# A change to a kernel

A Trainium2 kernel in Tile. Each change is traced through the code before it is run; then its result is given, and at the end why.

## The inputs

From the reference program:

~~~python
D_MODEL = 1024
BATCH = 1
SEQ = 512
DEPTH = 1
DEC_BATCH = 1
DEC_SEQ = 1024
PAST_LEN = 128
MLA_HEADS = 8
QK_NOPE = 128
QK_ROPE = 64
QK_HEAD = QK_NOPE + QK_ROPE
V_HEAD = 128
Q_LORA = 384
KV_LORA = 256
MLA_WIDTH = MLA_HEADS * V_HEAD
ROPE_THETA = 10000.0
Q_BLOCK = 128
SSM_EXPAND = 2
SSM_INNER = SSM_EXPAND * D_MODEL
SSM_HEADDIM = 64
SSM_HEADS = SSM_INNER // SSM_HEADDIM
SSM_GROUPS = 4
SSM_STATE = 128
SSM_CONV_DIM = SSM_INNER + 2 * SSM_GROUPS * SSM_STATE
CONV_WIDTH = 5
CHUNK = 128
EPS = 1e-6
IN_SIZES = (Q_LORA, KV_LORA, QK_ROPE, MLA_WIDTH,
            SSM_INNER, SSM_CONV_DIM, SSM_HEADS, SSM_HEADS,
            D_MODEL, D_MODEL)
N_IN = Q_LORA + KV_LORA + QK_ROPE + MLA_WIDTH + SSM_INNER + SSM_CONV_DIM + 2 * SSM_HEADS + 2 * D_MODEL
kernel_name = 'hybrid_mla_ssd_gated_encoder'
~~~

The reference program's inputs, by name, type and shape:

~~~text
x_prompt: float32 [1, 512, 1024]
x_sample: float32 [1, 1024, 1024]
c_prompt: float32 [1, 1024]
c_sample: float32 [1, 1024]
norm_g: float32 [1, 1024]
w_ada: float32 [1, 1024, 3072]
b_ada: float32 [1, 3072]
w_in: float32 [1, 1024, 8960]
q_a_norm: float32 [1, 384]
w_q_up: float32 [1, 384, 1536]
kv_a_norm: float32 [1, 256]
w_kv_up: float32 [1, 256, 2048]
q_norm: float32 [1, 192]
k_norm: float32 [1, 192]
w_proj_a: float32 [1, 1024, 1024]
conv_w: float32 [1, 5, 3072]
conv_b: float32 [1, 3072]
dt_bias_f: float32 [1, 32]
dt_bias_b: float32 [1, 32]
a_log_f: float32 [1, 32]
a_log_b: float32 [1, 32]
d_f: float32 [1, 32]
d_b: float32 [1, 32]
ssm_norm: float32 [1, 2048]
w_proj_b: float32 [1, 2048, 1024]
w_out: float32 [1, 1024, 1024]
~~~

## The kernel

This version passes the check below. Parts that the changes do not touch are left out, as marked.

~~~python
from itertools import chain
import numpy as np
import concourse.bass as bass
import concourse.tile as tile
from concourse import bacc as _bacc, mybir
from concourse.bass_utils import run_bass_kernel_spmd
F32 = mybir.dt.float32
F32R = mybir.dt.float32r
U8 = mybir.dt.uint8
AF = mybir.ActivationFunctionType
ALU = mybir.AluOpType
AX = mybir.AxisListType
PSUM = bass.MemoryType.PSUM
DRAM = bass.MemoryType.DRAM
P = 128
T = 1536
W = 512
NW = 3
DM = 1024
KD = 8
H = 8
NOPE = 128
ROPE = 64
QH = 192
G = 4
E = 8
HH = 2
PPB = 10
RP = 0
RM0, RM1 = 0.45, 0.45
LAG = 1
SBB = 2
GI = 2
STG, KRB = 3, 2
ASC = 0.85
PHB = 3
VLAG = 2
ABB = 4
HLEAD = 3
SLAG = 0
XPB = 1
T1B = 1
TMPB = 1
STB = 1
MODV = ["ABABABAB"] * 3
NV = (0, 1)
ORDER = "l0 n0 l1 n1 a0 l2 m00 m10 a1 n2 m01 m11 m20 m21"
POOLSUB = ()
HEAD = 0
PEND = 0
NSTEP = 2
EBB = 2
WV = "SAV"
SB0 = 1
XDP = (0, 0, 0, 0, 0)
COFF = 3
DOFF = 3
TH0, LT0, AL0 = 4, 3, 2
KSB, GTB = 2, 1
NCH = 12
EPS = 1e-6
SEQS = ((0, 512), (512, 1024))
COLS = {}
_off = 0
for _n, _c in (("norm_g", 8), ("b_ada", 24), ("q_a", 3), ("kv_a", 2), ("conv_b", 24), ("conv_w", 120),
               ("ssm_norm", 16), ("d_f", 16), ("d_b", 16), ("qn", 1), ("kn", 1)):
    COLS[_n] = (_off, _c)
    _off += _c
NCOLS = _off
BLK_KRDT = 5
BLK_GATE = 6
BLK_Z = 14
BLK_XS = 30
BLK_B = 46
BLK_C = 50
BLK_GA = 54
BLK_GB = 62
NBLK = 70
def _body(nc, tc, A, O):
    V, S, GP, PE = nc.vector, nc.scalar, nc.gpsimd, nc.tensor
    pools = []
    def pool(name, bufs=1, space=None, side="left"):
        cm = tc.tile_pool(name=name, bufs=bufs, side=side) if space is None else tc.tile_pool(name=name, bufs=bufs, space=space)
        p = cm.__enter__()
        pools.append((name, cm))
        return p
    def close(*names):
        for name in names:
            i = max(i for i, (n, _) in enumerate(pools) if n == name)
            pools.pop(i)[1].__exit__(None, None, None)
    def r32(ap):
        return ap.bitcast(F32)
    def sub(out, a, b):
        V.tensor_tensor(out, a, b, op=ALU.subtract)
    def mm3(out, ah, al, bh, bl, first, last):
        PE.matmul(out, lhsT=ah, rhs=bh, start=first, stop=False)
        PE.matmul(out, lhsT=ah, rhs=bl, start=False, stop=False)
        PE.matmul(out, lhsT=al, rhs=bh, start=False, stop=last)
    def rstd(out, ss, n):
        S.activation(out, ss, AF.Ln, bias=epsc, scale=1.0 / n)
        S.activation(out, out, AF.Exp, scale=-0.5)
    const = pool("const")
    dram = pool("dram", space=DRAM)
    cols = const.tile([P, NCOLS], F32, name="cols")
    nc.sync.dma_start(out=cols, in_=A["cols"])
    rows = const.tile([P, 256], F32, name="rows")
    nc.sync.dma_start(out=rows, in_=A["rows"].partition_broadcast(P))
    cmat = const.tile([P, 5, P], F32, name="cmat")
    nc.sync.dma_start(out=cmat, in_=A["cmat"])
    maskb = const.tile([P, P], U8, name="maskb")
    ident, triF, triB, selL, selF = (cmat[:, i, :] for i in range(5))
    V.tensor_scalar(maskb, triF, -1.0, 1.0, op0=ALU.mult, op1=ALU.add)
    ones = const.tile([P, P], F32, name="ones")
    V.memset(ones, 1.0)
    epsc = const.tile([P, 1], F32, name="epsc")
    V.memset(epsc, EPS)
    half = const.tile([P, 8], F32, name="half")
    V.memset(half, -0.5)
    def col(name, i=0, n=1):
        o = COLS[name][0] + i
        return cols[:, o:o + n]
    cT = const.tile([P, KD, 2], F32, name="cT")
    nc.sync.dma_start(out=cT, in_=A["cT"])
    sc = const.tile([P, KD, 2], F32, name="sc")
    V.tensor_scalar(cT, cT, 0.5, None, op0=ALU.mult)
    S.activation(sc, cT, AF.Tanh)
    V.scalar_tensor_tensor(sc, sc, 1.0, cT, op0=ALU.add, op1=ALU.mult)
    cwh = const.tile([P, 144], F32, name="cwh")
    V.tensor_scalar(cwh, cols[:, COLS["conv_b"][0]:COLS["conv_b"][0] + 144], 0.5, None, op0=ALU.mult)
    dsum = const.tile([P, 16], F32, name="dsum")
    V.tensor_tensor(dsum, col("d_f", 0, 16), col("d_b", 0, 16), op=ALU.add)
    gqk = const.tile([P, 1], F32, name="gqk")
    V.tensor_tensor(gqk, col("qn"), col("kn"), op=ALU.mult)
    mod = const.tile([P, 2, KD, 2], F32, name="mod")
    gate = const.tile([P, KD, 2], F32, name="gate")
    qcT = [[dram.tile([P, W], F32, name=f"qcT{i}_{w}") for w in range(NW)] for i in range(5)]
    qnT = [[dram.tile([P, W], F32, name=f"qnT{i}_{w}") for w in range(NW)] for i in range(5)]
    krD = dram.tile([P, NCH, ROPE], F32, name="krD")
    sgA = [[dram.tile([P, W], F32, name=f"sgA{i}_{w}") for w in range(NW)] for i in range(8)]
    tga = [[dram.tile([P, W], F32, name=f"tga{i}_{w}") for w in range(NW)] for i in range(8)]
    tgb = [[dram.tile([P, W], F32, name=f"tgb{i}_{w}") for w in range(NW)] for i in range(8)]
    rsD = [[dram.tile([W], F32, name=f"rsD{i}_{w}") for w in range(NW)] for i in range(8)]
    aT = [[dram.tile([P, W], F32, name=f"aT{i}_{w}") for w in range(NW)] for i in range(8)]
    yT = [[dram.tile([P, W], F32, name=f"yT{i}_{w}") for w in range(NW)] for i in range(16)]
    arD = [dram.tile([64, P], F32, name=f"arD{c}") for c in range(NCH)]
    dtD = dram.tile([P, 4, 2, G, NCH * E], F32, name="dtD")
    xbD = [[dram.tile([P, W + P], F32, name=f"xbD{g}_{c}") for c in range(NCH)] for g in range(G)]
    sbD = [[dram.tile([P, W], F32, name=f"sbD{g}_{c}") for c in range(NCH)] for g in range(G)]
    scH = const.tile([P, KD, 2], F32R, name="scH")
    scL = const.tile([P, KD, 2], F32R, name="scL")
    V.tensor_copy(scH, sc)
    sub(scL, sc, r32(scH))
    hp = pool("hT")
    hH = [hp.tile([P, KD, W], F32R, name=f"hH{w}") for w in range(NW)]
    hL = [hp.tile([P, KD, W], F32R, name=f"hL{w}") for w in range(NW)]
    wp = pool("wp")
    mmp = pool("mmp", bufs=3, space=PSUM)
    smp = pool("smp", bufs=3, space=PSUM)
    p0 = pool("p0")
    xts = []
    def load_x(w):
        xt = p0.tile([P, KD, W], F32, name="xt", bufs=3)
        for q in range(2):
            nc.sync.dma_start(out=xt[:, 4 * q:4 * q + 4, :], in_=A["xT"][w, :, 4 * q:4 * q + 4, :])
        xts.append(xt)
    def norm_x(w):
        xt = xts[w]
        ss = p0.tile([P, W], F32, name="ss", bufs=2)
        eng = V if w in NV else GP
        for k in range(KD):
            if k == 0:
                S.activation(ss, xt[:, k, :], AF.Square)
            else:
                sq = p0.tile([P, W], F32, name="sq", bufs=3)
                S.activation(sq, xt[:, k, :], AF.Square)
                eng.tensor_tensor(ss, ss, sq, op=ALU.add)
        ps = smp.tile([P, W], F32, name="sm")
        PE.matmul(ps, lhsT=ones, rhs=ss, start=True, stop=True)
        rs = p0.tile([P, W], F32, name="rs", bufs=1)
        rstd(rs, ps, DM)
        V.tensor_tensor(xt, xt, rs.unsqueeze(1).broadcast_to([P, KD, W]), op=ALU.mult)
    def ada(hf):
        pss = [mmp.tile([2, W], F32, name="mm") for _ in range(2)]
        for k in range(KD):
            for j in range(2):
                o = (8 * j + 4 * hf) * P
                wa = p0.tile([P, W], F32, name="wa", bufs=8)
                nc.sync.dma_start(out=wa, in_=A["w_ada"][k, :, o:o + W])
                PE.matmul(pss[j], lhsT=sc[:, k, :], rhs=wa, start=k == 0, stop=k == KD - 1)
        pt = smp.tile([P, 2, 4, 2], F32, name="sm")
        for j in range(2):
            row = p0.tile([P, W], F32, name="row", bufs=2)
            S.copy(row[:2], pss[j])
            for m in range(4):
                PE.transpose(out=pt[:, j, m, :], in_=row[:2, m * P:(m + 1) * P], identity=ident[:2, :2])
        kk = slice(4 * hf, 4 * hf + 4)
        b4 = lambda name, i: col(name, i + 4 * hf, 4).unsqueeze(2).broadcast_to([P, 4, 2])
        V.tensor_tensor(mod[:, 1, kk], pt[:, 1], b4("b_ada", 8), op=ALU.add)
        V.scalar_tensor_tensor(mod[:, 1, kk], mod[:, 1, kk], 1.0, b4("norm_g", 0), op0=ALU.add, op1=ALU.mult)
        V.tensor_tensor(mod[:, 0, kk], pt[:, 0], b4("b_ada", 0), op=ALU.add)
    def modulate(w, hf):
        xt = xts[w]
        s = 0 if w == 0 else 1
        for k in range(4 * hf, 4 * hf + 4):
            if MODV[w][k] == "A":
                S.activation(xt[:, k, :], xt[:, k, :], AF.Identity, bias=mod[:, 0, k, s:s + 1], scale=mod[:, 1, k, s:s + 1])
                V.tensor_copy(hH[w][:, k, :], xt[:, k, :])
            else:
                V.tensor_scalar(xt[:, k, :], xt[:, k, :], mod[:, 1, k, s:s + 1], mod[:, 0, k, s:s + 1], op0=ALU.mult, op1=ALU.add)
                S.copy(hH[w][:, k, :], xt[:, k, :])
            (GP if (w, k) in POOLSUB else V).tensor_tensor(hL[w][:, k, :], xt[:, k, :], r32(hH[w][:, k, :]), op=ALU.subtract)
    for op in ORDER.split():
        dict(l=load_x, n=norm_x, a=ada, m=modulate)[op[0]](*map(int, op[1:]))
    close("p0")
    yp = pool("yp", bufs=2, space=PSUM)
    p1 = pool("p1")
    pS = pool("pb", side="right")
    def wsplit(src):
        ws = wp.tile([P, 4, P], F32, name="ws", bufs=2)
        nc.sync.dma_start(out=ws, in_=src)
        a = wp.tile([P, 4, P], F32R, name="wh", bufs=3)
        b = wp.tile([P, 4, P], F32R, name="wl", bufs=3)
        S.copy(a, ws)
        sub(b, ws, r32(a))
        return a, b
    def wblock(blk):
        return zip(*(wsplit(A["w_in"][blk, hf]) for hf in range(2)))
    def gate_ada(q):
        ps = smp.tile([2, W], F32, name="sm")
        for k in range(KD):
            wa = p1.tile([P, W], F32, name="raw0", bufs=1)
            nc.sync.dma_start(out=wa, in_=A["w_ada"][k, :, 16 * P + q * W:16 * P + (q + 1) * W])
            hl = p1.tile([P, 2 * W], F32, name="raw1", bufs=1).bitcast(F32R)
            ah, al = hl[:, :W], hl[:, W:]
            S.copy(ah, wa)
            sub(al, wa, r32(ah))
            mm3(ps, scH[:, k, :], scL[:, k, :], ah, al, k == 0, k == KD - 1)
            yield
        row = tmp("ft")
        S.copy(row[:2], ps)
        pt = smp.tile([P, 4, 2], F32, name="sm")
        for m in range(4):
            PE.transpose(out=pt[:, m, :], in_=row[:2, m * P:(m + 1) * P], identity=ident[:2, :2])
        gt = gate[:, 4 * q:4 * q + 4, :]
        V.tensor_tensor(gt, pt, col("b_ada", 16 + 4 * q, 4).unsqueeze(2).broadcast_to([P, 4, 2]), op=ALU.add)
        V.tensor_scalar(gt, gt, 0.5, None, op0=ALU.mult)
    def inproj_steps(blk, evac):
        wh, wl = wblock(blk)
        for w in range(NW):
            ps = mmp.tile([P, W], F32, name="mm")
            for k in range(KD):
                mm3(ps, wh[k // 4][:, k % 4, :], wl[k // 4][:, k % 4, :], hH[w][:, k, :], hL[w][:, k, :], k == 0, k == KD - 1)
            evac(w, ps)
            yield
    def inproj(blk, evac):
        for _ in inproj_steps(blk, evac):
            pass
    def tmp(name="tmp"):
        return (pS if name == "tmp" else p1).tile([P, W], F32, name=name, bufs=TMPB if name == "tmp" else 2)
    def chtile():
        return p1.tile([P, T], F32, name="ch", bufs=6)
    def rms_cols(tiles, gains, n, w, dst):
        ws_ = slice(w * W, (w + 1) * W)
        ss = None
        for t in tiles:
            q = tmp("zt")
            S.activation(q, t[:, ws_], AF.Square)
            if ss is None:
                ss = q
            else:
                V.tensor_tensor(ss, ss, q, op=ALU.add)
        ps = smp.tile([P, W], F32, name="sm")
        PE.matmul(ps, lhsT=ones, rhs=ss, start=True, stop=True)
        rs = tmp("zt")
        rstd(rs, ps, n)
        for t, g, d in zip(tiles, gains, dst):
            V.scalar_tensor_tensor(t[:, ws_], t[:, ws_], g, rs, op0=ALU.mult, op1=ALU.mult)
            nc.sync.dma_start(out=d[w], in_=t[:, ws_])
    def norm_qc(w):
        for js, name in (((3, 4), "kv_a"), ((0, 1, 2), "q_a")):
            ss = p1.tile([P, 2 * W], F32, name="raw1", bufs=1)
            ts = [p1.tile([P, W], F32, name="raw0", bufs=1), ss[:, W:]] if len(js) == 2 else \
                 [tmp("ft"), tmp("ft"), p1.tile([P, W], F32, name="raw0", bufs=1)]
            ss = ss[:, :W]
            for i, j in enumerate(js):
                nc.sync.dma_start(out=ts[i], in_=qcT[j][w])
                if i == 0:
                    S.activation(ss, ts[i], AF.Square)
                else:
                    sq = smp.tile([P, W], F32, name="sm")
                    S.activation(sq, ts[i], AF.Square)
                    V.tensor_tensor(ss, ss, sq, op=ALU.add)
            yield
            ps = smp.tile([P, W], F32, name="sm")
            PE.matmul(ps, lhsT=ones, rhs=ss, start=True, stop=True)
            rstd(ss, ps, len(js) * P)
            for i, j in enumerate(js):
                V.scalar_tensor_tensor(ts[i], ts[i], col(name, i), ss, op0=ALU.mult, op1=ALU.mult)
                nc.sync.dma_start(out=qnT[j][w], in_=ts[i])
            yield
    def evsplit(hi, lo, src):
        S.copy(hi, src)
        sub(lo, src, r32(hi))
    def early():
        nonlocal p2c, qtab, krr, skr, wk0
        p2c = pool("p2c", side="right")
        qtab = p2c.tile([P, 8, 4, 32], F32, name="qtab")
        krr = p2c.tile([P, NCH, ROPE], F32, name="krr")
        skr = p2c.tile([P, NCH], F32, name="skr")
        ca, cb = chtile(), chtile()
        rope = ca[:, 0:512].rearrange("p (b t r) -> p b t r", b=8, t=2)
        nc.sync.dma_start(out=rope, in_=A["rope"])
        ktab = ca[:, 512:1536].rearrange("p (b t r) -> p b t r", b=8, t=4)
        for tab, ro in ((ktab, 192), (qtab, 128)):
            for j, (tr, g0) in enumerate(((0, 0), (0, 32), (1, 32), (1, 0))):
                V.scalar_tensor_tensor(tab[:, :, j, :], rope[:, :, tr, :], -1.0 if j == 2 else 1.0,
                                       rows[:, ro + g0:ro + g0 + 32].unsqueeze(1).broadcast_to([P, 8, 32]), op0=ALU.mult, op1=ALU.mult)
        kr = cb[:, 0:768].rearrange("p (b r) -> p b r", b=NCH)
        nc.sync.dma_start(out=kr, in_=krD)
        krt = cb[:, 768:1536].rearrange("p (b r) -> p b r", b=NCH)
        kra = p1.tile([P, 2 * W], F32, name="raw1", bufs=1)[:, 0:768].rearrange("p (b r) -> p b r", b=NCH)
        S.activation(krt, kr, AF.Square)
        V.tensor_reduce(skr, krt, axis=AX.X, op=ALU.add)
        for (o, n) in SEQS:
            b0, nb = o // P, n // P
            bb = slice(b0, b0 + nb)
            V.tensor_tensor(kra[:, bb, :], kr[:, bb, :], ktab[:, :nb, 0:2, :].rearrange("p b t r -> p b (t r)"), op=ALU.mult)
            V.tensor_tensor(krt[:, bb, 0:32], kr[:, bb, 32:64], ktab[:, :nb, 2, :], op=ALU.mult)
            V.tensor_tensor(krt[:, bb, 32:64], kr[:, bb, 0:32], ktab[:, :nb, 3, :], op=ALU.mult)
        V.tensor_tensor(krr, kra, krt, op=ALU.add)
        load_qc(0, 0)
        wk0 = kv_weights(p2c, 0)
    QC = {}
    def loadsplit(pl, srcs, w):
        n = 6 if pl is p3 else 1
        hi = pl.tile([P, 4, W], F32R, name="hi", bufs=n)
        lo = pl.tile([P, 4, W], F32R, name="lo", bufs=n)
        for j in range(4):
            sg = pl.tile([P, W], F32, name="sg", bufs=4 if pl is p3 else 2)
            nc.sync.dma_start(out=sg, in_=srcs[j][w])
            evsplit(hi[:, j, :], lo[:, j, :], sg)
        return hi, lo
    def wq(src):
        ws = p3w.tile([P, 4, P], F32, name="ws", bufs=2)
        nc.sync.dma_start(out=ws, in_=src)
        a = p3w.tile([P, 4, P], F32R, name="wh", bufs=3)
        b = p3w.tile([P, 4, P], F32R, name="wl", bufs=3)
        evsplit(a, b, ws)
        return a, b
    def stage(src, n=W):
        sg = p2c.tile([P, W], F32, name="stg", bufs=STG)
        nc.sync.dma_start(out=sg[:, :n], in_=src)
        return sg[:, :n]
    def kv_weights(pl, hd):
        wkh = pl.tile([P, 2, 256], F32R, name="wkh", bufs=1 if pl is p2c else 2)
        wkl = pl.tile([P, 2, 256], F32R, name="wkl", bufs=1 if pl is p2c else 2)
        for k in range(2):
            evsplit(wkh[:, k, :], wkl[:, k, :], stage(A["w_kv"][hd, k], 256))
        return wkh, wkl
    def load_qc(si, w):
        o, n = SEQS[si]
        pq = p2c if (si, w) != (1, 0) else p2
        qh = pq.tile([P, 5, W], F32R, name="qh", bufs=1)
        ql = pq.tile([P, 5, W], F32R, name="ql", bufs=1)
        for j in (3, 4, 0, 1, 2):
            evsplit(qh[:, j, :], ql[:, j, :], stage(qnT[j][o // W + w]))
        QC[si, w] = (qh, ql)
    p2c = qtab = krr = skr = p2 = spp = wk0 = p3 = p3w = None
    kd = chtile()
    inproj(BLK_KRDT, lambda w, ps: S.copy(kd[:, w * W:(w + 1) * W], ps))
    NDT = 2 * G * NCH * E
    ND = G * NCH * E
    c5 = lambda t: t.rearrange("p (d g c e) -> p d g c e", d=2, g=G, c=NCH)
    fl = lambda t: t.rearrange("p d g c e -> p (d g c e)")
    s0, s1, s2 = chtile(), chtile(), chtile()
    d0 = [chtile(), chtile()]
    kr = s2[:, :NDT].rearrange("p (c r) -> p c r", c=NCH)
    dtr = c5(s0[:, :NDT])
    dta = [c5(d0[i // 2][:, (i % 2) * NDT:(i % 2 + 1) * NDT]) for i in range(4)]
    for q in range(3):
        ps = smp.tile([P, 4, P], F32, name="sm")
        for i in range(4):
            c = q * 4 + i
            PE.transpose(out=ps[:, i, :], in_=kd[:, c * P:(c + 1) * P], identity=ident)
        S.copy(kr[:, q * 4:(q + 1) * 4, :], ps[:, :, 0:ROPE])
        for d in range(2):
            V.tensor_tensor(dtr[:, d, :, q * 4:(q + 1) * 4, :],
# ... lines 388 to 394 left out
    S.activation(u, u, AF.Exp, scale=-1.0)
    zz = s1[:, :NDT]
    V.tensor_scalar(zz, u, 2.0, None, op0=ALU.add)
    V.reciprocal(zz, zz)
    V.tensor_tensor(zz, zz, u, op=ALU.mult)
    z2 = u
    V.tensor_tensor(z2, zz, zz, op=ALU.mult)
# ... lines 402 to 405 left out
    V.scalar_tensor_tensor(pq, pq, 1.0, zz, op0=ALU.add, op1=ALU.mult)
    V.tensor_scalar(x, x, 0.0, None, op0=ALU.max)
    dt = fl(dta[0])
    V.scalar_tensor_tensor(dt, pq, 2.0, x, op0=ALU.mult, op1=ALU.add)
    ea = pS.tile([P, 2, P], F32, name="cu", bufs=2)[:, 0, 0:64]
# ... lines 411 to 417 left out
    for d, (tri, sel) in enumerate(((triF, selL), (triB, selF))):
        ps = smp.tile([P, ND], F32, name="sm")
        PE.matmul(ps, lhsT=tri, rhs=a[:, d].rearrange("p g c e -> p (g c e)"), start=True, stop=True)
        ac = dta[1][:, d].rearrange("p g c e -> p (g c e)")
        S.copy(ac, ps)
        pl = smp.tile([P, ND], F32, name="sm")
        PE.matmul(pl, lhsT=sel, rhs=ac, start=True, stop=True)
        dc = dta[2][:, d].rearrange("p g c e -> p (g c e)")
        V.tensor_tensor(dc, pl, ac, op=ALU.subtract)
        V.tensor_scalar(dc, dc, 0.0, None, op0=ALU.min)
# ... lines 428 to 436 left out
    for c in range(NCH):
        ps = smp.tile([64, P], F32, name="sm")
        PE.transpose(out=ps, in_=act[:, c, :], identity=ident)
        ar = pS.tile([P, 2, P], F32, name="cu", bufs=2)[0:64, 0]
        S.copy(ar, ps)
        nc.sync.dma_start(out=arD[c], in_=ar)
    def filler(kind, i):
        if kind == "qc":
            def ev(w, ps):
                t = tmp("ft")
                S.copy(t, ps)
                nc.sync.dma_start(out=qcT[i][w], in_=t)
            return inproj_steps(i, ev)
        elif kind == "gate":
            def ev(w, ps):
                t = tmp("ft")
                S.activation(t, ps, AF.Tanh, scale=0.5)
                V.scalar_tensor_tensor(t, t, 1.0, ps, op0=ALU.add, op1=ALU.mult)
                nc.sync.dma_start(out=sgA[i][w], in_=t)
            return inproj_steps(BLK_GATE + i, ev)
        else:
            dst = tga if kind == "ga" else tgb
            def ev(w, ps):
                t = tmp("ft")
                S.activation(t, ps, AF.Tanh, scale=0.5)
                nc.sync.dma_start(out=dst[i][w], in_=t)
            return inproj_steps((BLK_GA if kind == "ga" else BLK_GB) + i, ev)
    fillers = [("qc", i) for i in range(5)] + [(k, i) for k in ("gate", "ga", "gb") for i in range(8)]
    cuts = (0, 7, 14, 21, 27)
    def conv_block(blk, out):
        tix = blk - BLK_XS
        raw1 = None
        def ev(w, ps):
            nonlocal raw1
            if w == 0:
                raw = p1.tile([P, W], F32, name="raw0", bufs=1)
                S.copy(raw, ps)
                conv(raw, 0, 512)
            else:
                if w == 1:
                    raw1 = p1.tile([P, 2 * W], F32, name="raw1", bufs=1)
                S.copy(raw1[:, (w - 1) * W:w * W], ps)
                if w == 2:
                    conv(raw1, 512, 1024)
        def conv(raw, o, n):
            acc = out[:, o:o + n]
            S.activation(acc, raw, AF.Identity, bias=cwh[:, tix:tix + 1], scale=cwh[:, 24 + 48 + tix:24 + 48 + tix + 1])
            for k in (1, 3, 0, 4):
                d = k - 2
                lo, hi = max(0, -d), min(n, n - d)
                V.scalar_tensor_tensor(acc[:, lo:hi], raw[:, lo + d:hi + d], cwh[:, 24 + 24 * k + tix:24 + 24 * k + tix + 1],
                                       acc[:, lo:hi], op0=ALU.mult, op1=ALU.add)
            S.activation(raw, acc, AF.Tanh)
            V.scalar_tensor_tensor(acc, raw, 1.0, acc, op0=ALU.add, op1=ALU.mult)
        inproj(blk, ev)
    pending = []
    for g in range(G):
        Bt, Ct = chtile(), chtile()
        xs = [chtile() for _ in range(4)]
        conv_block(BLK_B + g, Bt)
        if PEND == 1:
            for f in pending:
                f()
            pending = []
        conv_block(BLK_C + g, Ct)
        for i in range(4):
            conv_block(BLK_XS + 4 * g + i, xs[i])
        dg = pS.tile([P, 4, 2, NCH, E], F32, name="dg", bufs=1)
        nc.sync.dma_start(out=dg.rearrange("p f d c e -> p f d (c e)"), in_=dtD[:, :, :, g, :])
        dt_, ac_, dd_, cd_ = (dg[:, i] for i in range(4))
        def tok(c, name, bufs):
            cs_ = slice(c * P, (c + 1) * P)
            px = smp.tile([P, W], F32, name="sm")
            for i in range(4):
                PE.transpose(out=px[:, i * P:(i + 1) * P], in_=xs[i][:, cs_], identity=ident)
            pb = smp.tile([P, P], F32, name="sm")
            PE.transpose(out=pb, in_=Bt[:, cs_], identity=ident)
            xb = pS.tile([P, W + P], F32, name=name, bufs=bufs)
            S.copy(xb[:, :W], px)
            S.copy(xb[:, W:], pb)
            return xb
        def weighted(px, d, c):
            xd = tmp()
            (GP if XDP[d] else V).tensor_tensor(xd.rearrange("p (e q) -> p e q", e=E), px.rearrange("p (e q) -> p e q", e=E),
                            dd_[:, d, c, :].unsqueeze(2).broadcast_to([P, E, 64]), op=ALU.mult)
            return xd
        def advance(st, ps, d, c, new):
            if st is None:
                S.copy(new, ps)
            else:
                (GP if XDP[2 + d] else V).tensor_tensor(new.rearrange("p (e q) -> p e q", e=E), st.rearrange("p (e q) -> p e q", e=E),
                                cd_[:, d, c, :].unsqueeze(2).broadcast_to([P, E, 64]), op=ALU.mult)
                V.tensor_tensor(new, new, ps, op=ALU.add)
            return new
        def prepass(o, n):
            c0, c1 = o // P, (o + n) // P
            st = None
            for c in range(c1 - 1, c0, -1):
                xb = tok(c, "xp", XPB)
                nc.sync.dma_start(out=xbD[g][c], in_=xb)
                xd = weighted(xb[:, :W], 1, c)
                ps = smp.tile([P, W], F32, name="sm")
                PE.matmul(ps, lhsT=xb[:, W:], rhs=xd, start=True, stop=True)
                st = advance(st, ps, 1, c, p1.tile([P, W], F32, name="raw0", bufs=1) if st is None else st)
                nc.sync.dma_start(out=sbD[g][c - 1], in_=st)
                yield
        def mainpass(o, n):
# ... lines 544 to 546 left out
            def head(c):
# ... lines 548 to 550 left out
                else:
                    xb = pS.tile([P, W + P], F32, name="xb", bufs=2)
# ... lines 553 to 555 left out
                if c < c1 - 1:
                    sb = pS.tile([P, W], F32, name="sb", bufs=SBB)
                    nc.sync.dma_start(out=sb, in_=sbD[g][c])
                pc = smp.tile([P, P], F32, name="sm")
                PE.matmul(pc, lhsT=Bt[:, cs_], rhs=Ct[:, cs_], start=True, stop=True)
                cu = pS.tile([P, 2, P], F32, name="cu", bufs=2)
# ... lines 562 to 564 left out
            def decays(c):
                eb = {}
                for d in [0] * (c > c0) + [1] * (c < c1 - 1):
                    eb[d] = pS.tile([P, 4, P], F32, name="eb", bufs=EBB)
                    r0 = 32 * d + 8 * g
                    for j in range(2):
                        nc.sync.dma_start(out=eb[d][j * 64:j * 64 + 64],
                                          in_=arD[c][r0:r0 + 8, :].rearrange("(i j) l -> j i l", j=2)[j].partition_broadcast(64))
                    S.activation(eb[d], eb[d], AF.Exp)
                stt[c]["eb"] = eb
            def carried(c):
                cs_ = slice(c * P, (c + 1) * P)
                eb = stt[c]["eb"]
                for d in sorted(eb):
                    st = stt[c]["sb" if d else "sf"]
                    ps = smp.tile([P, 4, P], F32, name="sm")
                    for i in range(4):
                        PE.matmul(ps[:, i, :], lhsT=st[:, i * P:(i + 1) * P], rhs=Ct[:, cs_], start=True, stop=True)
                    V.tensor_tensor(eb[d], eb[d], ps, op=ALU.mult)
                if len(eb) == 2:
                    (GP if XDP[4] else V).tensor_tensor(eb[1], eb[1], eb[0], op=ALU.add)
                stt[c]["off"] = eb[max(eb)]
            def state(c):
                stt[c]["sf"] = sf[0]
                if c < c1 - 1:
                    xd = weighted(stt[c]["xt"], 0, c)
                    ps = smp.tile([P, W], F32, name="sm")
                    PE.matmul(ps, lhsT=stt[c]["bt"], rhs=xd, start=True, stop=True)
                    sf[0] = advance(sf[0], ps, 0, c, pS.tile([P, W], F32, name="stf", bufs=2))
            def weights(c, u):
                cu = stt[c]["cu"]
                e0 = u * HH
                ab = pS.tile([P, 2, HH, P], F32, name="ab", bufs=ABB)
# ... lines 598 to 602 left out
                wt = pS.tile([P, HH, P], F32, name="wt", bufs=LAG + 2)
                t1 = pS.tile([P, HH, P], F32, name="t1", bufs=T1B)
# ... lines 605 to 618 left out
                        (GP if WV[2] == "P" else V).scalar_tensor_tensor(wt[:, e], cu[:, 0, :], dt_[:, 0, c, e0 + e:e0 + e + 1], t1[:, e], op0=ALU.mult, op1=ALU.add)
                else:
                    (GP if WV[2] == "P" else V).tensor_tensor(wt, wt, t1, op=ALU.add)
# ... lines 622 to 625 left out
            def products(c, u):
                e0 = u * HH
                wt = stt.pop((c, u))
                if u == 0:
                    stt[c]["py"] = yp.tile([P, 4, P], F32, name="py")
                py = stt[c]["py"]
                for e in range(e0, e0 + HH):
                    j = e % 2
                    PE.matmul(py[j * 64:j * 64 + 64, e // 2, :], lhsT=stt[c]["xt"][:, e * 64:e * 64 + 64], rhs=wt[:, e - e0, :], start=True, stop=True)
            def tail(c):
                cs_ = slice(c * P, (c + 1) * P)
                off = stt[c]["off"]
                V.tensor_tensor(off, off, stt[c]["py"], op=ALU.add)
                for i in range(4):
                    V.scalar_tensor_tensor(xs[i][:, cs_], xs[i][:, cs_], dsum[:, 4 * g + i:4 * g + i + 1], off[:, i, :],
                                           op0=ALU.mult, op1=ALU.add)
# ... lines 642 to 664 left out
        def filling():
            for i in range(cuts[g], cuts[g + 1]):
                yield from filler(*fillers[i])
        fill = filling()
        due = 0.0
        def feed(n):
            nonlocal due
            due += n
            while due >= 1:
                due -= 1
                next(fill, None)
        for _ in prepass(*SEQS[0]):
            feed(RP)
        pre = prepass(*SEQS[1])
        for i, _ in enumerate(mainpass(*SEQS[0])):
            if i % 2:
                next(pre, None)
            feed(RM0)
        for _ in pre:
            pass
        for _ in mainpass(*SEQS[1]):
            feed(RM1)
        for _ in fill:
            pass
        if g == G - 1:
            close("pb")
            early()
        beside = gate_ada(g) if g < 2 else chain(*(norm_qc(w) for w in range(NW))) if g == 2 else iter(())
        for i in range(4):
            def zev(w, ps, i=i):
                ws_ = slice(w * W, (w + 1) * W)
                t = tmp("zt")
                S.activation(t, ps, AF.Tanh, scale=0.5)
                V.scalar_tensor_tensor(t, t, 1.0, ps, op0=ALU.add, op1=ALU.mult)
                V.scalar_tensor_tensor(xs[i][:, ws_], t, 0.5, xs[i][:, ws_], op0=ALU.mult, op1=ALU.mult)
            for _ in inproj_steps(BLK_Z + 4 * g + i, zev):
                for _ in range(NSTEP if g == 2 else 1):
                    next(beside, None)
        for w in range(NW):
            pending.append(lambda xs=xs, g=g, w=w: rms_cols(xs, [col("ssm_norm", 4 * g + i) for i in range(4)], 512, w, yT[4 * g:4 * g + 4]))
        if PEND == 0 or g == G - 1:
            for f in pending:
                f()
            pending = []
    for f in fillers[cuts[G]:]:
        for _ in filler(*f):
            pass
    close("p1", "yp", "smp", "mmp", "wp", "hT")
    spp = pool("spp", bufs=5, space=PSUM)
    tpp = pool("tpp", bufs=2, space=PSUM)
    pop = pool("pop", bufs=1, space=PSUM)
    p2 = pool("p2")
    def merge(*lists):
        out = []
        for r, l in enumerate(lists):
            scale, l = l if isinstance(l, tuple) else (1.0, l)
            out += [((i + 0.5) / len(l) * scale, r, i, f) for i, f in enumerate(l)]
        for _, _, _, f in sorted(out, key=lambda x: x[:3]):
            f()
    QR, KV, PT, GT = {}, {}, {}, {}
    def q_raw(si, pr, w):
        st = {}
        def start():
            if w == 0:
                wqh = p2.tile([P, 3, 384], F32R, name="wqh", bufs=1)
                wql = p2.tile([P, 3, 384], F32R, name="wql", bufs=1)
                for k in range(3):
                    evsplit(wqh[:, k, :], wql[:, k, :], stage(A["w_q"][pr, k], 384))
                QR[si, pr, "w"] = (wqh, wql)
            st["ssq"] = p2.tile([P, 4, 2], F32, name="ssq", bufs=2)
            st["qrw"] = p2.tile([P, 4, 2, P], F32, name="qrw", bufs=2)
            st["qrr"] = p2.tile([P, 4, 2, P], F32, name="qrr", bufs=2)
            st["qy"] = p2.tile([P, 4, 2, ROPE], F32, name="qy", bufs=1)
            st["qx"] = p2.tile([P, 4, 2, ROPE], F32, name="qx", bufs=1)
        def block(b):
# ... lines 740 to 742 left out
            ps = spp.tile([P, W], F32, name="sp")
# ... lines 744 to 746 left out
            sq = p2.tile([P, 2, QH], F32, name="sq", bufs=2)
# ... lines 748 to 756 left out
        def finish():
            for d in range(2):
                GP.tensor_tensor(st["qrr"].rearrange("p b h d -> p (b h) d")[:, :, 64 * d:64 * d + 64],
                                 st["qy"].rearrange("p b h r -> p (b h) r"), st["qx"].rearrange("p b h r -> p (b h) r"), op=ALU.add)
            rq = p2.tile([P, 4, 2], F32, name="rq", bufs=4)
            rqn = p2.tile([P, 4, 2], F32, name="rqn", bufs=4)
            V.tensor_scalar(st["ssq"], st["ssq"], QH * EPS, None, op0=ALU.add)
            GP.tensor_tensor(rq, st["ssq"], half[:, 0:8].rearrange("p (b h) -> p b h", h=2), op=ALU.pow)
            V.tensor_scalar(rqn, rq, -1.0, None, op0=ALU.mult)
            QR[si, pr, w] = (st["qrw"], st["qrr"], rq, rqn)
        return [start] + [lambda b=b: block(b) for b in range(4)] + [finish]
    def kv_prep(si, hd):
# ... lines 769 to 771 left out
        def weights():
            wk["w"] = wk0 if (si, hd) == (0, 0) else kv_weights(p2, hd)
        th.append(weights)
        for w in range(n // W):
            st = {}
            def half_window(w, b2, st):
                wkh, wkl = wk["w"]
                qh, ql = QC[si, w]
                if b2 == 0:
                    st["vh"] = p2.tile([P, 4, P], F32R, name="vh", bufs=4)
                    st["vl"] = p2.tile([P, 4, P], F32R, name="vl", bufs=4)
                    st["ssk"] = p2.tile([P, 4], F32, name="ssk", bufs=2)
                    st["krw"] = p2.tile([P, 4, P], F32, name="krw", bufs=KRB)
                ps = spp.tile([P, 2, 256], F32, name="sp")
# ... lines 786 to 791 left out
                sq = p2.tile([P, 2, QH], F32, name="sq", bufs=2)
# ... lines 793 to 796 left out
            def scale(w, st):
                rk = p2.tile([P, 4], F32, name="rk", bufs=2)
                bw = slice(o // P + w * 4, o // P + w * 4 + 4)
                V.tensor_tensor(st["ssk"], st["ssk"], skr[:, bw], op=ALU.add)
                V.tensor_scalar(st["ssk"], st["ssk"], 1.0 / QH, EPS, op0=ALU.mult, op1=ALU.add)
                GP.tensor_tensor(rk, st["ssk"], half[:, 0:4], op=ALU.pow)
                rkb = rk.unsqueeze(2).broadcast_to([P, 4, P])
                GP.tensor_tensor(st["krw"], st["krw"], rkb, op=ALU.mult)
                st["ks"] = p2.tile([P, 4, P], F32, name="ks", bufs=KSB)
                for d in range(2):
                    GP.tensor_tensor(st["ks"][:, :, 64 * d:64 * d + 64], krr[:, bw], rk.unsqueeze(2).broadcast_to([P, 4, ROPE]), op=ALU.mult)
            def turn_n(w, st):
                kh = p2.tile([P, W], F32R, name="kh", bufs=4)
                kl = p2.tile([P, W], F32R, name="kl", bufs=4)
                pn = spp.tile([P, W], F32, name="sp")
                for b in range(4):
                    PE.transpose(out=pn[:, b * P:(b + 1) * P], in_=st["krw"][:, b], identity=ident)
                evsplit(kh, kl, pn)
                st["k"] = (kh, kl)
            def turn_r(w, st):
                kx = p2.tile([P, W], F32R, name="kx", bufs=4)
                pk = spp.tile([P, W], F32, name="sp")
                for b in range(4):
                    PE.transpose(out=pk[:, b * P:(b + 1) * P], in_=st["ks"][:, b], identity=ident)
                S.copy(kx, pk)
                sub(kx[64:128], pk[64:128], r32(kx[64:128]))
                KV[si, hd, w] = (*st["k"], kx, st["vh"], st["vl"])
# ... lines 824 to 826 left out
    def scores(u):
# ... lines 828 to 832 left out
        def turn_n():
            qrw, qrr, rq, rqn = QR[si, hd // 2, w]
            nh = p2.tile([P, W], F32R, name="nh", bufs=2)
            nl = p2.tile([P, W], F32R, name="nl", bufs=2)
            pn = spp.tile([P, W], F32, name="sp")
            for b in range(4):
                PE.transpose(out=pn[:, b * P:(b + 1) * P], in_=qrw[:, b, h], identity=ident)
            S.activation(nh, pn, AF.Copy, scale=gqk)
            V.scalar_tensor_tensor(nl, pn, gqk, r32(nh), op0=ALU.mult, op1=ALU.subtract)
            st["n"] = (nh, nl)
        def turn_r():
            qrw, qrr, rq, rqn = QR[si, hd // 2, w]
            xh = p2.tile([P, W], F32R, name="xh", bufs=2)
            xl = p2.tile([64, W], F32R, name="xl", bufs=2)
            pk = spp.tile([P, W], F32, name="sp")
            for b in range(4):
                PE.transpose(out=pk[:, b * P:(b + 1) * P], in_=qrr[:, b, h], identity=ident)
            S.copy(xh, pk)
            sub(xl, pk[0:64], r32(xh[0:64]))
            st["x"] = (xh, xl)
            PT[u] = []
            st["su"] = p2.tile([P, nw, 4], F32, name="su", bufs=4)
        def block(b):
# ... lines 856 to 858 left out
            sm = p2.tile([P, 8], F32, name="smx", bufs=8)
            sps = []
            for k in range(nw):
                out = spp.tile([P, W], F32, name="sp")
# ... lines 863 to 874 left out
            pp = [p2.tile([P, W], F32, name="pp", bufs=PPB) for _ in range(nw)]
# ... lines 876 to 878 left out
        def gates():
# ... lines 880 to 883 left out
            pt = spp.tile([4, P], F32, name="sp")
            PE.transpose(out=pt, in_=su[:, 0], identity=ident)
            rt = p2.tile([4, P], F32, name="rt", bufs=2)
            S.copy(rt, pt)
            nc.sync.dma_start(out=rsD[hd][o // W + w].rearrange("(b q) -> b q", b=4), in_=rt)
            rb = p2.tile([P, W], F32, name="rb", bufs=1)
            nc.sync.dma_start(out=rb, in_=rsD[hd][o // W + w].partition_broadcast(P))
            gt = p2.tile([P, W], F32, name="gt", bufs=GTB)
# ... lines 892 to 896 left out
    def values(u):
# ... lines 898 to 901 left out
        def turn(sbk):
            tp = tpp.tile([P, W], F32, name="tp")
            for b in range(4):
                PE.transpose(out=tp[:, b * P:(b + 1) * P], in_=PT[u][b][sbk // 4][:, sbk % 4 * P:(sbk % 4 + 1) * P], identity=ident)
            ph = p2.tile([P, W], F32R, name="ph", bufs=PHB)
            pl = p2.tile([P, W], F32R, name="pl", bufs=PHB)
            evsplit(ph, pl, tp)
            st[sbk] = (ph, pl)
        def block(sbk):
            if sbk == 0:
                st["po"] = pop.tile([P, W], F32, name="po")
            vh, vl = KV[si, hd, sbk // 4][3:]
            mm3(st["po"], vh[:, sbk % 4, :], vl[:, sbk % 4, :], *st[sbk], sbk == 0, sbk == nb - 1)
            if sbk == nb - 1:
                gt = GT.pop(u)
                V.scalar_tensor_tensor(gt, st["po"], 0.5, gt, op0=ALU.mult, op1=ALU.mult)
                nc.sync.dma_start(out=aT[hd][o // W + w], in_=gt)
# ... lines 919 to 930 left out
    def prep(i, *fs):
        extra[max(i, first)][0] += fs
# ... lines 933 to 981 left out
    mmp = pool("mm3", bufs=6, space=PSUM)
    p3 = pool("p3")
    acc = [p3.tile([P, KD, W], F32, name=f"acc{w}") for w in range(NW)]
    def product(ps, ws, ys, ks):
        for k in ks:
            (wh, wl), (yh, yl) = ws[k // 4], ys[k // 4]
            mm3(ps, wh[:, k % 4, :], wl[:, k % 4, :], yh[:, k % 4, :], yl[:, k % 4, :], k == ks[0], k == ks[-1])
    ys = [y0]
    for sweep in ((0,), (1, 2)):
        for m in range(8):
            ww = wq(A["w_pb"][0, m]) if sweep[0] or m else w0
            for w in sweep:
                ps = mmp.tile([P, W], F32, name="mm")
# ... lines 995 to 998 left out
    for kq in range(1, 4):
        ys = [loadsplit(p3, yT[4 * kq:4 * kq + 4], w) for w in range(NW)]
        for m in range(8):
            ww = wq(A["w_pb"][kq, m])
            for w in range(NW):
                ps = mmp.tile([P, W], F32, name="mm")
                product(ps, [ww], [ys[w]], range(4))
                V.tensor_tensor(acc[w][:, m, :], acc[w][:, m, :], ps, op=ALU.add)
                if kq == 3:
                    t = p3.tile([P, W], F32, name="tg", bufs=4)
                    nc.sync.dma_start(out=t, in_=tgb[m][w])
                    V.scalar_tensor_tensor(acc[w][:, m, :], t, 1.0, acc[w][:, m, :], op0=ALU.add, op1=ALU.mult)
    for kq in range(2):
        ys = [loadsplit(p3, aT[4 * kq:4 * kq + 4], w) for w in range(NW)]
        for m in range(8):
            ww = wq(A["w_pa"][kq, m])
            for w in range(NW):
                ps = mmp.tile([P, W], F32, name="mm")
                product(ps, [ww], [ys[w]], range(4))
                t = p3.tile([P, W], F32, name="tg", bufs=4)
# ... lines 1019 to 1022 left out
    for w in range(NW):
        for q in range(2):
            hi = p3.tile([P, 4, W], F32R, name="hi", bufs=6)
            lo = p3.tile([P, 4, W], F32R, name="lo", bufs=6)
# ... lines 1027 to 1029 left out
    for m in range(8):
        ww = [wq(A["w_out"][q, m]) for q in range(2)]
        for w in range(NW):
            s = 0 if w == 0 else 1
            ps = mmp.tile([P, W], F32, name="mm")
            product(ps, ww, mg[2 * w:2 * w + 2], range(8))
            t = p3.tile([P, W], F32, name="tg", bufs=4)
# ... lines 1037 to 1040 left out
def _rope_tables():
    half = ROPE // 2
    inv = np.exp(np.float32(-np.log(10000.0)) * np.arange(half, dtype=np.float32) / np.float32(half)).astype(np.float32)
    ang = np.arange(1024, dtype=np.float32)[:, None] * inv[None, :]
    t = np.stack([np.cos(ang), np.sin(ang)], 1).astype(np.float32)
    return np.ascontiguousarray(t.reshape(8, P, 2, half).transpose(1, 0, 2, 3))
def _constants():
    i = np.arange(P)
    ident = np.eye(P, dtype=np.float32)
    triF = (i[:, None] <= i[None, :]).astype(np.float32)
    triB = (i[:, None] >= i[None, :]).astype(np.float32)
    selL = np.zeros((P, P), np.float32)
    selL[P - 1] = 1.0
    selF = np.zeros((P, P), np.float32)
    selF[0] = 1.0
    cmat = np.ascontiguousarray(np.stack([ident, triF, triB, selL, selF], 1))
    return cmat, _rope_tables()
def _layout(d):
    d = {k: np.asarray(v) for k, v in d.items()}
    col = lambda v: v.reshape(-1, P).T
# ... lines 1061 to 1069 left out
    xT = x.T.reshape(KD, P, NW, W).transpose(2, 1, 0, 3)
# ... lines 1071 to 1075 left out
    w_in = order.reshape(2, 4, P, NBLK, P).transpose(3, 0, 2, 1, 4)
# ... lines 1077 to 1084 left out
def kernel(**inputs):
    arrays = _layout(inputs)
    nc = _bacc.Bacc("TRN2", target_bir_lowering=False, num_devices=1)
    A = {k: nc.dram_tensor(k, v.shape, mybir.dt.from_np(v.dtype), kind="ExternalInput").ap() for k, v in arrays.items()}
    O = {"oT": nc.dram_tensor("oT", (NW, 8, P, W), F32, kind="ExternalOutput").ap()}
    with tile.TileContext(nc) as tc:
        _body(nc, tc, A, O)
    if not nc.is_finalized():
        nc.finalize()
    r = run_bass_kernel_spmd(nc, [arrays], core_ids=[0])
    y = r.results[0]["oT"].transpose(0, 3, 1, 2).reshape(T, DM)
    return (np.ascontiguousarray(y[:512])[None], np.ascontiguousarray(y[512:])[None])
~~~

## The check

Each version is built for the chip and then run in the instruction-level simulator with its race detector on. The run must end, and the outputs must be finite and agree with the reference within bounds. A version can fail by a data race, a semaphore race, a deadlock, NaN or inf, wrong values, a read of memory that it has not written, or a refusal by the build. The simulator fills memory that was never written with NaN and refuses most reads of bytes that still belong to an earlier tile. Tile gives a tile its slot at its first write; tiles of one tag take their slots in the order in which the code first writes them, while other ready work may be reordered; a deadlock over slots is found when the kernel is built.

## Change 1, to the kernel above

~~~diff
--- before.py
+++ after.py
@@ -31,12 +31,13 @@
 LAG = 1
 SBB = 2
 GI = 2
-STG, KRB = 3, 2
+STG = 3
+KRB = 2
 ASC = 0.85
 PHB = 3
 VLAG = 2
 ABB = 4
-HLEAD = 3
+HLEAD = 2
 SLAG = 0
 XPB = 1
 T1B = 1
@@ -44,19 +45,24 @@
 STB = 1
 MODV = ["ABABABAB"] * 3
 NV = (0, 1)
-ORDER = "l0 n0 l1 n1 a0 l2 m00 m10 a1 n2 m01 m11 m20 m21"
+LXQ = "s"
+ORDER = "a0 l0 n0 l1 m00 a1 n1 w l2 m01 m10 b00 b10 m11 n2 b01 b11 m20 m21 b02 b12"
 POOLSUB = ()
 HEAD = 0
 PEND = 0
 NSTEP = 2
+cuts = (1, 7, 14, 21, 28)
 EBB = 2
 WV = "SAV"
 SB0 = 1
 XDP = (0, 0, 0, 0, 0)
 COFF = 3
 DOFF = 3
-TH0, LT0, AL0 = 4, 3, 2
-KSB, GTB = 2, 1
+TH0 = 5
+LT0 = 3
+AL0 = 2
+KSB = 2
+GTB = 1
 NCH = 12
 EPS = 1e-6
 SEQS = ((0, 512), (512, 1024))
@@ -156,12 +162,14 @@
     wp = pool("wp")
     mmp = pool("mmp", bufs=3, space=PSUM)
     smp = pool("smp", bufs=3, space=PSUM)
+    pre0 = pool("pre")
+    kd = pre0.tile([P, T], F32, name="kd", bufs=1)
     p0 = pool("p0")
     xts = []
     def load_x(w):
         xt = p0.tile([P, KD, W], F32, name="xt", bufs=3)
         for q in range(2):
-            nc.sync.dma_start(out=xt[:, 4 * q:4 * q + 4, :], in_=A["xT"][w, :, 4 * q:4 * q + 4, :])
+            dict(s=nc.sync, a=nc.scalar, g=nc.gpsimd)[LXQ].dma_start(out=xt[:, 4 * q:4 * q + 4, :], in_=A["xT"][w, :, 4 * q:4 * q + 4, :])
         xts.append(xt)
     def norm_x(w):
         xt = xts[w]
@@ -189,7 +197,7 @@
                 PE.matmul(pss[j], lhsT=sc[:, k, :], rhs=wa, start=k == 0, stop=k == KD - 1)
         pt = smp.tile([P, 2, 4, 2], F32, name="sm")
         for j in range(2):
-            row = p0.tile([P, W], F32, name="row", bufs=2)
+            row = p0.tile([P, W], F32, name="row", bufs=1)
             S.copy(row[:2], pss[j])
             for m in range(4):
                 PE.transpose(out=pt[:, j, m, :], in_=row[:2, m * P:(m + 1) * P], identity=ident[:2, :2])
@@ -209,12 +217,6 @@
                 V.tensor_scalar(xt[:, k, :], xt[:, k, :], mod[:, 1, k, s:s + 1], mod[:, 0, k, s:s + 1], op0=ALU.mult, op1=ALU.add)
                 S.copy(hH[w][:, k, :], xt[:, k, :])
             (GP if (w, k) in POOLSUB else V).tensor_tensor(hL[w][:, k, :], xt[:, k, :], r32(hH[w][:, k, :]), op=ALU.subtract)
-    for op in ORDER.split():
-        dict(l=load_x, n=norm_x, a=ada, m=modulate)[op[0]](*map(int, op[1:]))
-    close("p0")
-    yp = pool("yp", bufs=2, space=PSUM)
-    p1 = pool("p1")
-    pS = pool("pb", side="right")
     def wsplit(src):
         ws = wp.tile([P, 4, P], F32, name="ws", bufs=2)
         nc.sync.dma_start(out=ws, in_=src)
@@ -223,6 +225,36 @@
         S.copy(a, ws)
         sub(b, ws, r32(a))
         return a, b
+    wA = wB = None
+    def ahead():
+        nonlocal wA, wB
+        wA = list(zip(*(wsplit(A["w_in"][BLK_KRDT, hf]) for hf in range(2))))
+        wB = []
+        for hf in range(2):
+            ws = wp.tile([P, 4, P], F32, name="ws", bufs=2)
+            nc.sync.dma_start(out=ws, in_=A["w_in"][0, hf])
+            a, b = (p0.tile([P, W], F32, name="wa", bufs=8).bitcast(F32R).rearrange("p (k c) -> p k c", k=4) for _ in range(2))
+            S.copy(a, ws)
+            sub(b, ws, r32(a))
+            wB.append((a, b))
+        wB = list(zip(*wB))
+    def begin(q, w):
+        wh, wl = (wA, wB)[q]
+        ps = mmp.tile([P, W], F32, name="mm")
+        for k in range(KD):
+            mm3(ps, wh[k // 4][:, k % 4, :], wl[k // 4][:, k % 4, :], hH[w][:, k, :], hL[w][:, k, :], k == 0, k == KD - 1)
+        if q == 0:
+            S.copy(kd[:, w * W:(w + 1) * W], ps)
+        else:
+            t = pre0.tile([P, W], F32, name="ft", bufs=2)
+            S.copy(t, ps)
+            nc.sync.dma_start(out=qcT[0][w], in_=t)
+    for op in ORDER.split():
+        dict(l=load_x, n=norm_x, a=ada, m=modulate, w=ahead, b=begin)[op[0]](*map(int, op[1:]))
+    close("p0")
+    yp = pool("yp", bufs=2, space=PSUM)
+    p1 = pool("p1")
+    pS = pool("pb", side="right")
     def wblock(blk):
         return zip(*(wsplit(A["w_in"][blk, hf]) for hf in range(2)))
     def gate_ada(q):
@@ -256,19 +288,12 @@
         for _ in inproj_steps(blk, evac):
             pass
     def tmp(name="tmp"):
-        return (pS if name == "tmp" else p1).tile([P, W], F32, name=name, bufs=TMPB if name == "tmp" else 2)
+        return dict(tmp=pS, ft=pre0).get(name, p1).tile([P, W], F32, name=name, bufs=TMPB if name == "tmp" else 2)
+    free = [kd]
     def chtile():
-        return p1.tile([P, T], F32, name="ch", bufs=6)
-    def rms_cols(tiles, gains, n, w, dst):
+        return free.pop() if free else p1.tile([P, T], F32, name="ch", bufs=5)
+    def rms_cols(tiles, gains, ss, n, w, dst):
         ws_ = slice(w * W, (w + 1) * W)
-        ss = None
-        for t in tiles:
-            q = tmp("zt")
-            S.activation(q, t[:, ws_], AF.Square)
-            if ss is None:
-                ss = q
-            else:
-                V.tensor_tensor(ss, ss, q, op=ALU.add)
         ps = smp.tile([P, W], F32, name="sm")
         PE.matmul(ps, lhsT=ones, rhs=ss, start=True, stop=True)
         rs = tmp("zt")
@@ -366,12 +391,11 @@
             evsplit(qh[:, j, :], ql[:, j, :], stage(qnT[j][o // W + w]))
         QC[si, w] = (qh, ql)
     p2c = qtab = krr = skr = p2 = spp = wk0 = p3 = p3w = None
-    kd = chtile()
-    inproj(BLK_KRDT, lambda w, ps: S.copy(kd[:, w * W:(w + 1) * W], ps))
     NDT = 2 * G * NCH * E
     ND = G * NCH * E
     c5 = lambda t: t.rearrange("p (d g c e) -> p d g c e", d=2, g=G, c=NCH)
     fl = lambda t: t.rearrange("p d g c e -> p (d g c e)")
+    free.clear()
     s0, s1, s2 = chtile(), chtile(), chtile()
     d0 = [chtile(), chtile()]
     kr = s2[:, :NDT].rearrange("p (c r) -> p c r", c=NCH)
@@ -462,7 +486,6 @@
                 nc.sync.dma_start(out=dst[i][w], in_=t)
             return inproj_steps((BLK_GA if kind == "ga" else BLK_GB) + i, ev)
     fillers = [("qc", i) for i in range(5)] + [(k, i) for k in ("gate", "ga", "gb") for i in range(8)]
-    cuts = (0, 7, 14, 21, 27)
     def conv_block(blk, out):
         tix = blk - BLK_XS
         raw1 = None
@@ -491,6 +514,7 @@
         inproj(blk, ev)
     pending = []
     for g in range(G):
+        free.append(kd)
         Bt, Ct = chtile(), chtile()
         xs = [chtile() for _ in range(4)]
         conv_block(BLK_B + g, Bt)
@@ -688,20 +712,31 @@
             pass
         if g == G - 1:
             close("pb")
+            free.append(kd)
             early()
         beside = gate_ada(g) if g < 2 else chain(*(norm_qc(w) for w in range(NW))) if g == 2 else iter(())
+        if g == G - 1:
+            t = p1.tile([P, 2 * W], F32, name="raw1", bufs=1)
+            ss = [t[:, :W], t[:, W:], p1.tile([P, W], F32, name="raw0", bufs=1)]
+        else:
+            ss = [pS.tile([P, 4, P], F32, name="eb", bufs=EBB).rearrange("p i l -> p (i l)") for _ in range(2)] + \
+                 [pS.tile([P, W], F32, name="sb", bufs=SBB)]
         for i in range(4):
-            def zev(w, ps, i=i):
+            def zev(w, ps, i=i, xs=xs, ss=ss):
                 ws_ = slice(w * W, (w + 1) * W)
                 t = tmp("zt")
                 S.activation(t, ps, AF.Tanh, scale=0.5)
                 V.scalar_tensor_tensor(t, t, 1.0, ps, op0=ALU.add, op1=ALU.mult)
                 V.scalar_tensor_tensor(xs[i][:, ws_], t, 0.5, xs[i][:, ws_], op0=ALU.mult, op1=ALU.mult)
+                q = tmp("zt") if i else ss[w]
+                S.activation(q, xs[i][:, ws_], AF.Square)
+                if i:
+                    V.tensor_tensor(ss[w], ss[w], q, op=ALU.add)
             for _ in inproj_steps(BLK_Z + 4 * g + i, zev):
                 for _ in range(NSTEP if g == 2 else 1):
                     next(beside, None)
         for w in range(NW):
-            pending.append(lambda xs=xs, g=g, w=w: rms_cols(xs, [col("ssm_norm", 4 * g + i) for i in range(4)], 512, w, yT[4 * g:4 * g + 4]))
+            pending.append(lambda xs=xs, g=g, w=w, ss=ss: rms_cols(xs, [col("ssm_norm", 4 * g + i) for i in range(4)], ss[w], 512, w, yT[4 * g:4 * g + 4]))
         if PEND == 0 or g == G - 1:
             for f in pending:
                 f()
@@ -709,7 +744,7 @@
     for f in fillers[cuts[G]:]:
         for _ in filler(*f):
             pass
-    close("p1", "yp", "smp", "mmp", "wp", "hT")
+    close("p1", "pre", "yp", "smp", "mmp", "wp", "hT")
     spp = pool("spp", bufs=5, space=PSUM)
     tpp = pool("tpp", bufs=2, space=PSUM)
     pop = pool("pop", bufs=1, space=PSUM)
~~~

### Trace

1. Hunks in order.
- Constants are split; HLEAD goes 3→2 and TH0 4→5.
- LXQ="s" is new. ORDER gains the ops w and b. cuts becomes (1,7,14,21,28).
- Pool "pre" (left side) is opened before p0, with kd [P,1536].
- The load_x queue is chosen by LXQ and is still nc.sync.
- "row" bufs go 2→1.
- The ORDER loop and the yp/p1/pb pools move below the new ahead() and begin(). Tags touched: wp ws/wh/wl, p0 "wa", mmp "mm", pre "ft". qcT[0] is written.
- tmp("ft") moves to pre. A `free` list hands out kd. "ch" bufs go 6→5. rms_cols takes ss as an argument.
- The KRDT inproj is removed; `free.clear()` is added.
- `free.append(kd)` runs per group and before early().
- ss tiles come from eb/sb, or from raw1/raw0 for g=3. Squares accumulate in zev.
- "pre" is added to the close list.

2. ORDER dependencies: a0 l0 n0 l1 m00 a1 n1 w l2 m01 m10 b00 b10 m11 n2 b01 b11 m20 m21 b02 b12. xts is appended in order 0,1,2 before each use. m00 reads mod[:, :, 0:4] from a0 and xt0 after n0. m01 follows a1. b00/b10 read hH[0] for k 0..7, written by m00 and m01. b01 follows m10 and m11; b02 follows n2, m20, m21. Every hH/hL read has its writer earlier in the code.

3. Slots in the prologue.
- "mm" has 3 bufs. a0's two pss are released after `S.copy(row[:2], pss[j])`; a1 takes two more.
- "row" with 1 buf: row j=1 waits on the four transposes of row j=0, which need nothing later.
- "wa" has 8 bufs. The 32 ada tiles are released by their matmuls, all before w. ahead() then holds 4 until b12, and no later "wa" is allocated.
- wA holds 2 of 3 wh and 2 of 3 wl until b02. The next wblock is in the first conv_block, after b02.
- ws has 2 bufs and 4 uses, each released by copy and sub.
No cycle forms.

4. Operand legality in ahead(). An F32 tile bitcast to F32R, written by `S.copy` and `sub`, gives [P,512] viewed as [P,4,128]. The later dims step within the row. As lhsT it has K=128, M=128. wB after `list(zip(*wB))` is [(a0,a1),(b0,b1)], so `wh, wl` unpack as in wblock. Block 0 is the "qc" 0 block (`inproj_steps(i, ev)` with i=0), and the store goes to qcT[0][w].

5. Filler coverage. There are 29 fillers, indices 0..28. The groups run 1–6, 7–13, 14–20, 21–27, and the tail runs index 28. Index 0 is replaced by begin(1,w). qc 1..4 finish in g=0, before norm_qc reads qcT at g=2. Nothing is skipped.

6. Pool nesting, left side. Open order is const, hT, wp, pre, p0. p0 closes, then p1 opens. The close list frees p1, pre, then wp, hT, which is stack order. On PSUM the order is yp, smp, mmp, also reversed. Banks stay 3+3+2=8. The tail filler uses tmp("ft") in pre before the close.

7. SBUF, per partition.
- hT: 6×16 KiB = 96 KiB.
- wp: 8×2 = 16 KiB.
- p0: xt 48, ss 4, sq 6, rs 2, wa 16, row 2 = 78 KiB.
- pre: 6+4 = 10 KiB.
- Subtotal 200 KiB = 204800 B.
- const: NCOLS = 8+24+3+2+24+120+16+16+16+1+1 = 231, so cols 924 B. rows 1024, cmat 2560, maskb 128, ones 512, epsc 4, half 32, cT 64, sc 64, cwh 576, dsum 64, gqk 4, mod 128, gate 64, scH 64, scL 64. Sum 6276 B, slightly more with padding.
Total 211076 B. The Trainium skill, "SBUF — State Buffer", gives about 208 KiB usable. About 1,750 B remain for padding of sixteen small tiles. With row at 2 bufs the total would be 213124 B; at 1 buf it fits. In the main phase, ch loses 6 KiB and ft 4 KiB from p1, and pre adds the same 10 KiB, so the total is unchanged.

8. kd reuse. After `free.clear()`, s0, s1, s2 and d0[0..1] take 5 "ch" tiles in 5 bufs, and kd is read by the transposes. In each group the first chtile() pops kd as Bt, and Ct plus four xs take 5 bufs. kd is one tile, so writes to Bt by conv are ordered by Tile after the earlier transposes or mainpass reads. conv writes columns 0:512 and 512:1536 before tok reads them. Lines 388–436 are partly left out, so how long dta and `act` live is not visible. The group's dt values come from dtD, so the five tiles are done before the group's ch writes.

9. Group boundary. Ct of g+1 needs a slot. The old Ct is released after mainpass g. The old xs are released after rms_cols, which runs at the end of group g because PEND=0. Five live tiles never exceed five slots.

10. early() at g=3. ca pops kd, dead as Bt after mainpass. cb takes the slot of Ct while four xs are live, 5 in total. rope is written to ca[0:512] by DMA and ktab to ca[512:1536], each before it is read.

11. ss for g<3. It takes two "eb" tiles (EBB=2) and one "sb" tile. The first write is the Square at i=0 for w=0,1,2, over the full 512 columns. The previous eb tiles are released by tail(), in the mainpass already traced. They are held until rms_cols of the same group, which precedes decays of g+1. gate_ada and norm_qc use raw0, raw1, ft and sm, never eb or sb. mainpass lines are partly left out; no printed line keeps an eb or sb past it.

12. ss for g=3. pb is closed, so raw1 and raw0 are used, and beside is empty. kra in early() holds raw1 until `V.tensor_tensor(krr, kra, krt)`, which needs only krD, rope and cb. ss[0] and ss[1] are the halves of one tile, each fully written at i=0. The tile is released after both rms_cols matmuls. The tail filler uses neither tag.

13. "zt" with 2 bufs. Per zev, t is released after the xs update and q after the add into ss[w]. The next t waits on the previous t, already finished. rms_cols takes only rs. The values match the old code: the sum over four xs of squares after gating, in the same add order, with n=512. xs is scaled only later, in rms_cols. The add has both inputs starting at partition 0.

14. HLEAD and TH0 are used in left-out lines (mainpass and the attention schedule). Their effect cannot be traced; the printed slot counts are unchanged.

15. Weighing. No printed line gives a race, an unwritten read or a slot cycle. The riskiest items are the prologue SBUF total, closed by `row ... bufs=1` at 211076 B plus padding against about 212992 B, and the reuse of kd, closed by it being a single tracked tile. The untraceable schedule constants remain a residual risk of deadlock. The version is expected to pass; a refusal for space is the next most likely outcome.

Verdict before the run: it passes the check (chance of passing: 77 in 100).

### Result

The version passed the check.

## Why change 1 passed

A near version deadlocked:

~~~text
DeadlockException: Deadlock detected!
Tile ch_13505 (needed by I-13515, InstDMACopy from kernel.py::338) is waiting for a slot of tag 'ch' (without tag= or offset=, a tile's tag is its name) of pool 'p1' (bufs=5); all of that tag's slots are held by ch_10863, ch_10864, ch_10865, ch_10866, ch_13504.
Tile stg_14403 (needed by I-14404, InstDMACopy from kernel.py::371) is waiting for a slot of tag 'stg' (without tag= or offset=, a tile's tag is its name) of pool 'p2c' (bufs=3); all of that tag's slots are held by stg_14288, stg_14292, stg_14296.
[cut]
~~~

From that version to this one:

~~~diff
--- before.py
+++ after.py
@@ -32,10 +32,11 @@
 SBB = 2
 GI = 2
-STG, KRB = 3, 2
+STG = 3
+KRB = 2
 ASC = 0.85
 PHB = 3
 VLAG = 2
 ABB = 4
-HLEAD = 3
+HLEAD = 2
 SLAG = 0
 XPB = 1
@@ -45,9 +46,11 @@
 MODV = ["ABABABAB"] * 3
 NV = (0, 1)
-ORDER = "l0 a0 n0 l1 m00 a1 n1 w l2 m01 m10 b00 b10 m11 n2 b01 b11 m20 m21 b02 b12"
+LXQ = "s"
+ORDER = "a0 l0 n0 l1 m00 a1 n1 w l2 m01 m10 b00 b10 m11 n2 b01 b11 m20 m21 b02 b12"
 POOLSUB = ()
 HEAD = 0
 PEND = 0
 NSTEP = 2
+cuts = (1, 7, 14, 21, 28)
 EBB = 2
 WV = "SAV"
@@ -56,6 +59,9 @@
 COFF = 3
 DOFF = 3
-TH0, LT0, AL0 = 4, 3, 2
-KSB, GTB = 2, 1
+TH0 = 5
+LT0 = 3
+AL0 = 2
+KSB = 2
+GTB = 1
 NCH = 12
 EPS = 1e-6
@@ -164,5 +170,5 @@
         xt = p0.tile([P, KD, W], F32, name="xt", bufs=3)
         for q in range(2):
-            nc.sync.dma_start(out=xt[:, 4 * q:4 * q + 4, :], in_=A["xT"][w, :, 4 * q:4 * q + 4, :])
+            dict(s=nc.sync, a=nc.scalar, g=nc.gpsimd)[LXQ].dma_start(out=xt[:, 4 * q:4 * q + 4, :], in_=A["xT"][w, :, 4 * q:4 * q + 4, :])
         xts.append(xt)
     def norm_x(w):
@@ -481,5 +487,4 @@
             return inproj_steps((BLK_GA if kind == "ga" else BLK_GB) + i, ev)
     fillers = [("qc", i) for i in range(5)] + [(k, i) for k in ("gate", "ga", "gb") for i in range(8)]
-    cuts = (1, 7, 14, 21, 27)
     def conv_block(blk, out):
         tix = blk - BLK_XS
@@ -708,4 +713,5 @@
         if g == G - 1:
             close("pb")
+            free.append(kd)
             early()
         beside = gate_ada(g) if g < 2 else chain(*(norm_qc(w) for w in range(NW))) if g == 2 else iter(())
~~~

The place that separates the two versions is `early()` at g=3, after "ch" drops to `bufs=5`. It opens with `ca, cb = chtile(), chtile()` while the four `xs` still hold slots. The line `free.append(kd)` just before `early()` gives `ca` the kd tile, so only `cb` needs a slot: 4+1=5.

The near version lacks that line and needs 4+2=6. Its message shows ch_13505 waiting for a slot that a DMA needs; line 338 of that version is the first write of `cb`, `nc.sync.dma_start(out=kr, in_=krD)`. The holders are ch_10863 to ch_10866, whose four consecutive numbers fit the four `xs`, and ch_13504, the tile made just before `cb`, which is `ca`.

The printed code gives the cycle. `ca` is read until `kra` and `krt` are formed, and these need `kr` in `cb`. The `xs` are freed only after `rms_cols`, which reads `ss`. At g=3 two of the three `ss` lie in a "raw1" tile with `bufs=1`, first written after `kra` of the same tag. The "stg" wait is likely a consequence; the message is cut.

The rule comes from the check and the message: a tile takes its slot at its first write, in code order within a tag, and waits while all slots are held. The original kernel was protected by `bufs=6`. The simulator pass settles nothing about the chip.

The trace in hindsight. Step 10 decided it: `ca` pops kd, and `cb` beside four `xs` makes 5. Step 15 ranked SBUF space first and closed kd reuse on tile tracking, without naming `free.append(kd)` before `early()`.

Step 12 is false in "needs only krD, rope and cb": `ktab`, built in `ca`, also reads `rows`. The step's conclusion stands.

Step 7's sums recount correctly: 6276, 211076 and 213124 B; `row` at 2 bufs in this layout is not run.

Steps 8 (the five "ch" tiles finishing), 11 (eb and sb release) and 14 rested on left-out lines. The pass settles those doubts and the padding margin for the build and simulator.

To carry over. When a tag's `bufs` is cut and a reused tile makes up the missing slot, count the live tiles at every call that allocates from that tag, helpers such as `early()` included. Where the count exceeds `bufs`, check whether the holders' release depends on the waiting tile, also through another single-slot tag.
